# A change to a kernel

A Trainium2 kernel in raw Bass. Each change is traced through the code before it is run; then its result is given, and at the end why.

## The inputs

From the reference program:

~~~python
D_MODEL = 2048
BATCH = 1
SEQ = 512
DEPTH = 1
CTX_LEN = 256
GRID_W = 64
S5_WIDTH = 1024
S5_GROUP = 16
S5_GROUPS = S5_WIDTH // S5_GROUP
S5_STATE = 64
HY_WIDTH = 1024
HY_BANDS = 16
HY_POS_DIM = 1 + 2 * HY_BANDS
HY_HIDDEN = 64
HY_DECAY_TARGET = 1e-2
HY_FAST_PCT = 0.3
HY_SLOW_PCT = 1.5
SHORT_CONV = 3
D_FF = -(-8 * D_MODEL // (3 * 256)) * 256
IN_COLS = S5_WIDTH + 3 * HY_WIDTH + 2 * D_MODEL
N_ADA = 6
EPS = 1e-6
DT_MIN = 1e-3
DT_MAX = 1e-1
kernel_name = "hybrid_s5_hyena_prefix_dit_block"
~~~

The reference program's inputs, by name, type and shape:

~~~text
x: float32 [1, 512, 2048]
c: float32 [1, 2048]
ctx: float32 [1, 256, 2048]
c_ctx: float32 [2048]
w_ada: float32 [1, 2048, 12288]
b_ada: float32 [1, 12288]
norm_mix: float32 [1, 2048]
w_in: float32 [1, 2048, 8192]
s5_a_re: float32 [1, 2, 64, 64]
s5_a_im: float32 [1, 2, 64, 64]
s5_log_dt: float32 [1, 2, 64]
s5_b_re: float32 [1, 2, 64, 64, 16]
s5_b_im: float32 [1, 2, 64, 64, 16]
s5_c_re: float32 [1, 2, 64, 16, 64]
s5_c_im: float32 [1, 2, 64, 16, 64]
s5_d: float32 [1, 1024]
w_glu: float32 [1, 1024, 4096]
hy_conv_w: float32 [1, 3, 3072]
hy_conv_b: float32 [1, 3072]
hy_f1_w: float32 [1, 33, 64]
hy_f1_b: float32 [1, 64]
hy_f1_freq: float32 [1, 64]
hy_f2_w: float32 [1, 64, 64]
hy_f2_b: float32 [1, 64]
hy_f2_freq: float32 [1, 64]
hy_f3_w: float32 [1, 64, 2048]
hy_decay: float32 [1, 2, 1024]
hy_bias: float32 [1, 1024]
w_hy_out: float32 [1, 1024, 2048]
w_out: float32 [1, 2048, 2048]
norm_ffn: float32 [1, 2048]
w_ffn_in: float32 [1, 2048, 11264]
w_ffn_out: float32 [1, 5632, 2048]
norm_f: float32 [2048]
~~~

## The kernel

This version passes the check below. Parts that the changes do not touch are left out, as marked.

~~~python
import math
import numpy as np
import concourse.bass as bass
from concourse import mybir
P = 128
D = 2048
SEQ = 512
CTX = 256
GRID = 64
S5W = 1024
HYW = 1024
STATE = 64
GROUP = 16
HID = 64
# ... lines 15 to 17 left out
EPS = 1e-6
KT = D // P
# ... lines 20 to 25 left out
NCH = NC_CTX + NC_LAT
# ... lines 27 to 48 left out
V_CW, V_CB, V_HB, V_D4, V_NEGT, V_B4, V_SEL, NVEC = 176, 248, 272, 280, 312, 316, 380, 382
# ... lines 50 to 53 left out
MUL, ADD, SUB = ALU.mult, ALU.add, ALU.subtract
# ... lines 55 to 59 left out
class Chain:
    def __init__(self, eng, sem):
        self.eng, self.sem, self.base, self.k = eng, sem, 0, 0
# ... lines 63 to 67 left out
    def link(self, ins):
        self.mark(ins)
# ... lines 70 to 76 stand in the diff
        return nc.alloc_sbuf_tensor_at(name, shape, dt, offset=base + int(off_kb * kb))
    hw_raw = [at(f"hw_raw{s}", o, [P, HU]) for s, o in enumerate((0, 8, 16, 40))]
# ... lines 79 to 81 left out
    vecs = at("vecs", small, [P, NVEC])
# ... lines 83 to 88 left out
    ident = at("ident", o, [P, P]); o += P * 4 / kb
    ones = at("ones", o, [P, P]); o += P * 4 / kb
    pow_at = o
    pow_c = at("pow_c", o, [P, 2, CH + 1, NDQ]); o += 2 * (CH + 1) * NDQ * 4 / kb
# ... lines 93 to 118 stand in the diff
    h_hi = at("h_hi", 62, [P, KT, SEQ], F32R)
    h_lo = at("h_lo", 94, [P, KT, SEQ], F32R)
    hc_hi = at("hc_hi", 126, [P, KT, CTX], F32R)
    hc_lo = at("hc_lo", 142, [P, KT, CTX], F32R)
# ... lines 123 to 169 left out
    xacc = at("xacc", 126, [P, KT, SEQ])
# ... lines 171 to 176 left out
    ps = [nc.alloc_psum_tensor(f"ps{j}", [P, 512], F32) for j in range(8)]
# ... lines 178 to 180 left out
    s5a = at("s5a", 45, [P, 3, NDQ])
    def sem(name):
# ... lines 183 to 188 stand in the diff
    am_used, am_row, am_cmb, ada1_used = (sem(n) for n in
        ("ada_mix_used", "ada_rows_ready", "ada_columns_psum", "ada1_used"))
    s_rsp, s_rs, c_mod, cv_, ch_, cl_ = (sem(n) for n in
        ("rstd_psum", "rstd_ready", "mod_coef_ready", "hc_scaled", "hc_hi_ready", "hc_lo_ready"))
# ... lines 193 to 196 left out
    s_silu = sem("silu_c_ready")
    acc1_red, acc1_mod = sem("ada1_acc_reduced"), sem("ada1_coef_ready")
    s_h1p, s_h1a, s_h1 = sem("filter_psum"), sem("filter_arg"), sem("filter_sin")
    f3_ps, f3_free, s_win, s_tap = sem("f3_psum"), sem("f3_free"), sem("window_ready"), sem("taps_ready")
    s_absd, s_pz = sem("decay_abs"), sem("psum_cleared")
    kf_ps, kf_free = sem("kf_psum"), sem("kf_evac")
    kf_out = [sem(f"kf_stored{j}") for j in range(2)]
    lam_z, lam_s = sem("lam_arg"), sem("lam_sin")
    s_xp, s_sq, s_squ = sem("xp_ready"), sem("square_ready"), sem("square_used")
    s_xpo = [sem(f"xp_stored{g}") for g in range(4)]
    s_var, s_sqrt = sem("var_ready"), sem("sqrt_ready")
    s_ss = sem("sumsq_psum")
    s_cmod, s_hv, s_hh, s_hl = sem("const_ready"), sem("h_scaled"), sem("h_hi_ready"), sem("h_lo_ready")
# ... lines 210 to 227 left out
    yv, yh, yl = sem("Y_ready"), sem("Y_hi_ready"), sem("Y_lo_ready")
    cv_ps, cv_free, ov, oh, ol = (sem(n) for n in ("conv_psum", "conv_free", "hyo_ready", "hyo_hi_ready", "hyo_lo_ready"))
# ... lines 230 to 236 stand in the diff
    fa_free, ft_rd, fh_rd, fl_rd = (sem(n) for n in
        ("ffn_a_free", "ffn_prod_ready", "ffn_hi_ready", "ffn_lo_ready"))
# ... lines 239 to 263 left out
    with nc.Block() as block:
        @block.sync
        def _(sp):
            def x_in(g):
                sp.dma_start(x_raw[:, 4 * g:4 * g + 4, :], x_d[:, 4 * g:4 * g + 4, :]).then_inc(s_x[g], 16)
            def ada_mix(c):
                if c >= 3:
# ... lines 271 to 277 stand in the diff
                sp.dma_start(hw_raw[slot(n)][:, :], w_slice(n)).then_inc(w_ld[slot(n)], 16)
            sp.dma_start(vecs[:, :], vecs_d).then_inc(s_vec, 16)
            sp.dma_start(feats[:, :], feats_d).then_inc(s_filt, 16)
# ... lines 281 to 307 stand in the diff
                weights(n)
            def filter_spectrum(i):
                half, f = i // 4, i % 4
                if i >= 2:
                    sp.wait_ge(pq_ev, i - 1)
# ... lines 313 to 315 left out
            def gates_in(m):
                if m >= 2:
                    sp.wait_ge(m_sum, m - 1)
                sp.dma_start(gT[m % 2][:, :, :], gates_v[:, m].rearrange("g p t -> p g t")).then_inc(gt_in[m % 2], 16)
            sp.wait_ge(y_out, 128)
# ... lines 321 to 326 left out
            for b in range(2):
                sp.wait_ge(g_st[b], 16 * KT)
# ... lines 329 to 335 left out
            def ffn_weights(f):
                n = N_HU + f
                if f == 0:
                    sp.wait_ge(m_sum, KT)
                else:
                    sp.wait_ge(w_used, n - 3)
                sp.dma_start(hw_raw[slot(n)][:, 0:width(n)], ffn_slice(f)).then_inc(w_ld[slot(n)], 16)
# ... lines 343 to 348 left out
            for g in range(8):
                sp.wait_ge(o_rd, 2 * (g + 1))
                sp.dma_start(out_d[2 * g:2 * g + 2].rearrange("k p t -> p k t"),
                             xacc[:, 2 * g:2 * g + 2, :]).then_inc(s_out, 16)
            sp.wait_ge(s_out, 128)
        @block.gpsimd
        def _(pool):
            pool.memset(ones[:, :], 1.0).then_inc(s_cmod, 1)
            pool.dma_start(postab[:, :, :], postab_d).then_inc(s_pos, 16)
            pool.dma_start(c_raw[:, :, :], ctx_d).then_inc(s_ctx, 16)
            for g in range(4):
# ... lines 360 to 368 stand in the diff
            pool.dma_start(s5a[:, :, :], s5a_d).then_inc(s_par, 16)
            pool.dma_start(s5b[:, :, :, :], s5b_d).then_inc(s_bin, 16)
# ... lines 371 to 374 left out
            for half in range(2):
                for b in range(2):
                    pool.wait_ge(u_out[b], 32 * (half + 1))
                for j in range(4):
                    pool.dma_start(U4[32 * j:32 * j + 32, 16 * half:16 * half + 16, :],
                                   u_v[16 * half:16 * half + 16, :, j, :].rearrange("q h i -> h q i")
                                   ).then_inc(u4_in[half], 16)
# ... lines 382 to 386 left out
            for c in range(ST):
                pool.wait_ge(uh_rd, c + 1)
                pool.dma_start(uh_d[c], st_a[:, :]).then_inc(uh_out, 16)
                pool.wait_ge(x0_rd, c + 1)
                pool.dma_start(x0_d[c], st_c[:, :]).then_inc(x0_out, 16)
# ... lines 392 to 401 left out
            def store_y(half):
                pool.wait_ge(y_ev, 16 * half + 16)
                for j in range(4):
                    pool.dma_start(y_v[16 * half:16 * half + 16, :, j, :].rearrange("q h i -> h q i"),
                                   U4[32 * j:32 * j + 32, 16 * half:16 * half + 16, CTX // 4:]).then_inc(y_out, 16)
# ... lines 407 to 410 left out
            pool.dma_start(uh[:, 0:4, :], uh_d[0:4].rearrange("c p t -> p c t")).then_inc(uh_in[0], 16)
            for s in range(2):
                pool.dma_start(tf_raw[:, s, :, :], tabs_d[s].rearrange("p (t k) -> p t k", t=4)).then_inc(tf_in[s], 16)
            store_y(1)
            pool.dma_start(uh[:, 4:8, :], uh_d[4:8].rearrange("c p t -> p c t")).then_inc(uh_in[1], 16)
            for half in range(2):
                pool.dma_start(x0z[:, 4 * half:4 * half + 4, :],
                               x0_d[4 * half:4 * half + 4].rearrange("c p t -> p c t")).then_inc(x0_in[half], 16)
            pool.wait_ge(w_used, N_IN)
            for s in range(2):
                pool.dma_start(tg_raw[:, s, :, :], tabs_d[2 + s].rearrange("p (t k) -> p t k", t=4)).then_inc(tg_in[s], 16)
            pool.wait_ge(pq_ps, 8)
            pool.wait_ge(y_out, 128)
            pool.dma_start(y_st[:, :, :, :], y_d.rearrange("(c p) j i -> p c j i", p=P)).then_inc(y_in, 16)
            pool.wait_ge(pq_ev, 8)
            for r in range(64):
# ... lines 427 to 433 stand in the diff
        def _(act):
# ... lines 435 to 481 stand in the diff
            def h_hi_tile(k):
                act.wait_ge(s_hv, k + 1)
                act.activation(h_hi[:, k, :], x_raw[:, k, :], ACT.Identity, bias=md[:, k, 0:1]).then_inc(s_hh, 1)
# ... lines 485 to 514 stand in the diff
                return ps[u if u < U_K else (6, 0, 1, 2)[u - U_K]]
            def c_bank(u):
                return ps[4 + u // 2][:, CTX * (u % 2):CTX * (u % 2) + CTX] if u < U_K else ps[(7, 4, 5, 3)[u - U_K]][:, 0:CTX]
            def store_u(u):
# ... lines 519 to 523 left out
                act.activation(u_st[b][:, :, 0:CTX // 4], c_bank(u).rearrange("p (i j) -> p j i", j=4),
                               ACT.Copy).then_inc(u_fa, 1)
                act.wait_ge(u_fa, u + 1)
                act.dma_start(u_d[P * u:P * u + P], u_st[b][:, :, :]).then_inc(u_out[b], 16)
            act.wait_ge(s_par, 16)
            act.activation(lt[:, 0, :], s5a[:, 2, :], ACT.Exp).then_inc(lam_s, 1)
            for u in range(U_K, U_H):
# ... lines 531 to 533 left out
                if u == U_K:
# ... lines 535 to 538 left out
                    act.activation(lt[:, 8, :], lt[:, 6, :], ACT.Sin).then_inc(lam_s, 1)
                split_hi(2 * u + 3)
            def chunk_inputs(t):
                act.wait_ge(xs_ps, 2 * t + 2)
                for p in range(2):
                    for d in range(2):
# ... lines 545 to 548 left out
                        else:
                            act.activation(X[:, 0:NC_CTX, :, dq], src[:, NC_CTX - 1::-1, :], ACT.Copy)
                            act.activation(X[:, NC_CTX:NCH, :, dq], src[:, NCH - 1:NC_CTX - 1:-1, :],
                                           ACT.Copy).then_inc(xs_ev, 1)
            def input_matrices(t):
                for d in range(2):
                    act.wait_ge(bl_tr, 2 * t + d + 1)
                    for p in range(2):
                        act.activation(MT[p][d][:, :, :].rearrange("p a b -> p (a b)"), ps[4 + 2 * p + d][:, :],
                                       ACT.Copy).then_inc(mt_rd, 1)
# ... lines 559 to 701 left out
            def ffn_act_hi(g):
                act.wait_ge(ft_rd, g + 1)
                act.activation(a_hi[:, g % QTILES, :], f_t[:, :], ACT.Copy).then_inc(fh_rd, 1)
# ... lines 705 to 727 left out
        def _(dve):
            chain = Chain(dve, dch)
            link, mark = chain.link, chain.mark
            tt, ts, stt = dve.tensor_tensor, dve.tensor_scalar, dve.scalar_tensor_tensor
            def split_lo(n):
                s, w = slot(n), width(n)
                dve.wait_ge(w_hi, n + 1)
                tt(hw_lo[s][:, 0:w], hw_raw[s][:, 0:w], hw_hi[s][:, 0:w].bitcast(F32), SUB).then_inc(w_lo, 1)
# ... lines 736 to 743 left out
            def filter_argument(layer):
                dve.wait_ge(s_h1p, layer + 1)
                link(ts(fh[1][:, :], ps[0][0:HID, :], fpar[:, 2 * layer:2 * layer + 1],
                        fpar[:, 2 * layer + 1:2 * layer + 2], ADD, MUL))
                reduce_angle(fh[0][:, :], karg[:, :], fh[1][:, :], 0.0).then_inc(s_h1a, 1)
            def position(k):
                if k % 4 == 0:
                    dve.wait_ge(s_x[k // 4], 16)
                xk = x_raw[:, k, :].rearrange("p (r c) -> p r c", c=GRID)
                if k < 8:
                    pos = postab[:, k, 0:8].unsqueeze(2).to_broadcast([P, 8, GRID])
                else:
                    pos = postab[:, k - 8, 8:8 + GRID].unsqueeze(1).to_broadcast([P, 8, GRID])
# ... lines 757 to 763 stand in the diff
                if t == 0:
                    link(ins)
                    for c in range(2, 4):
                        ins = dve.memset(w[c][0:1, :], 0.0)
                ins.then_inc(f3_free, 1)
                dve.wait_ge(f3_free, t + 1)
                for half in range(2):
# ... lines 771 to 806 stand in the diff
                link(ins)
                ts(mu[:, c, :], md[:, c, 2:4], 1.0, vecs[:, V_NM + c:V_NM + c + 1], ADD, MUL).then_inc(c_mod, 1)
                dve.wait_ge(c_mod, c + 1)
            def h_scaled(k):
                dve.wait_ge(s_xpo[k // 4], 16)
                stt(x_raw[:, k, :], x_raw[:, k, :], mu[:, k, 0:1], rs_x[:, :], MUL, MUL).then_inc(s_hv, 1)
            def h_lo_tile(k):
# ... lines 814 to 844 stand in the diff
            L = [lt[:, j, :] for j in range(13)]
# ... lines 846 to 1083 left out
            def conv_out(i):
# ... lines 1085 to 1088 left out
                stt(cf[0][:, :], uh[:, i, :], vecs[:, V_HB + i:V_HB + i + 1], ps[6 + i % 2][:, :],
                    MUL, ADD).then_inc(cv_free, 1)
# ... lines 1091 to 1093 left out
                tt(hyo_lo[:, i, :], cf[1][:, :], hyo_hi[:, i, :].bitcast(F32), SUB).then_inc(ol, 1)
# ... lines 1095 to 1100 left out
            for c in range(4):
                dve.wait_ge(ygh, c + 1)
                tt(yg_lo[:, 2 * c:2 * c + 2, :], yg_f[:, 2 * c:2 * c + 2, :],
                   yg_hi[:, 2 * c:2 * c + 2, :].bitcast(F32), SUB).then_inc(ygl, 1)
                conv_out(4 + c)
            def merge(m):
# ... lines 1107 to 1114 left out
                tt(S1[b][:, :], S1[b][:, :], S0[b][:, :], ADD).then_inc(m_sum, 1)
            def merged_lo(m):
                dve.wait_ge(m_hi, m + 1)
                tt(mg_lo[:, m, :], S1[m % 2][:, :], mg_hi[:, m, :].bitcast(F32), SUB).then_inc(m_lo, 1)
# ... lines 1119 to 1137 left out
            def add_square(m):
                link(tt(ct[1][:, :], xacc[:, m, :], xacc[:, m, :], MUL))
# ... lines 1140 to 1146 stand in the diff
                dve.wait_ge(o_free, m + 1)
                add_square(m)
# ... lines 1149 to 1166 left out
            link(stt(mul_f[:, :], mod_x[:, 4 * KT:5 * KT], 1.0, vecs[:, V_NF:V_NF + KT], ADD, MUL))
            split_lo(N_HU + 1)
            residual(KT - 1)
# ... lines 1170 to 1176 stand in the diff
                link(tt(e, c, c, MUL))
                link(tt(e, e, a, MUL))
                link(ts(e, e, -0.5, 1.5, MUL, ADD))
                link(tt(rt[:, 4, :], e, c, MUL))
                for j in range(4):
                    ts(ct[3][:, P * j:P * j + P], ident[:, :], rt[:, 4, j:j + 1], None, MUL).then_inc(s_dg, 1)
                dve.wait_ge(s_rsb, v - 1)
            rstd_tokens(2)
            def scaled(k):
                if k >= 2:
                    dve.wait_ge(s_hl, KT + k - 1)
                stt(ct[1 + k % 2][:, :], xacc[:, k, :], mul_f[:, k:k + 1], ps[6][:, :], MUL, MUL).then_inc(s_hm, 1)
            scaled(0)
            for k in range(KT):
# ... lines 1191 to 1193 left out
                stt(h2_lo[:, k, :], ct[1 + k % 2][:, :], mod_x[:, 3 * KT + k:3 * KT + k + 1],
                    h2_hi[:, k, :].bitcast(F32), ADD, SUB).then_inc(s_hl, 1)
# ... lines 1196 to 1199 left out
            def ffn_product(g, done):
# ... lines 1201 to 1206 left out
                tt(a_lo[:, g % QTILES, :], f_t[:, :], a_hi[:, g % QTILES, :].bitcast(F32), SUB).then_inc(fl_rd, 1)
            def down(q, m):
# ... lines 1209 to 1211 left out
                stt(xacc[:, m, :], ps[4 + m % 2][:, :], mod_x[:, 5 * KT + m:5 * KT + m + 1], xacc[:, m, :],
                    MUL, ADD).then_inc(fd_free, 1)
# ... lines 1214 to 1252 left out
            for m in range(KT):
                stt(xacc[:, m, :], xacc[:, m, :], vecs[:, V_NO + m:V_NO + m + 1], ps[6][:, :], MUL, MUL).then_inc(o_rd, 1)
        @block.tensor
        def _(pe):
            mm = pe.matmul
            def product(out, wh, wl, xh, xl, nk, first=True, last=True):
                for k in range(nk):
                    mm(out, wh(k), xh(k), start=first and k == 0, stop=False)
                    mm(out, wh(k), xl(k), start=False, stop=False)
                    ins = mm(out, wl(k), xh(k), start=False, stop=last and k == nk - 1)
                return ins
            def w_tile(t, k0=0):
                return lambda k: t[:, (k0 + k) * P:(k0 + k + 1) * P]
# ... lines 1266 to 1280 stand in the diff
                    pe.wait_ge(s_h1, 2)
# ... lines 1282 to 1290 stand in the diff
                    pe.wait_ge(c_mod, c - 1)
                for j in range(KT):
                    g = j % 4
                    ins = mm(ps[6 + c % 2][32 * g:32 * g + 2, 0:2 * P], silu_c[:, j, :],
                             ada[c % 3][:, j, :, :].rearrange("p s m -> p (s m)"), start=j < 4, stop=j >= KT - 4,
                             skip_group_check=True, tile_position=(0, 32 * g))
                ins.then_inc(am_used, 1)
            def mix_columns(c):
                pe.wait_ge(am_row, c + 1)
                for v in range(2):
                    ins = mm(ps[6 + c % 2][:, 2 * P + 2 * v:2 * P + 2 * v + 2], arow[c % 2][:, P * v:P * v + P],
# ... lines 1302 to 1345 stand in the diff
                pe.wait_ge(s_hl, k + 1)
                pe.wait_ge(cl_, k + 1)
                for u in range(U_K):
                    c = slice((U_K * (k % 2) + u) * P, (U_K * (k % 2) + u + 1) * P)
                    wh, wl = hw_hi[s][:, c], hw_lo[s][:, c]
                    for j, (w, xt, ct_) in enumerate(((wh, h_hi, hc_hi), (wh, h_lo, hc_lo), (wl, h_hi, hc_hi))):
                        s0, s1 = k == 0 and j == 0, k == KT - 1 and j == 2
                        mm(ps[u][:, :], w, xt[:, k, :], start=s0, stop=s1)
                        ins = mm(ps[4 + u // 2][:, CTX * (u % 2):CTX * (u % 2) + CTX], w, ct_[:, k, :],
                                 start=s0 and u % 2 == 0, stop=s1, skip_group_check=True)
                if k % 2:
# ... lines 1357 to 1366 stand in the diff
                for j in range(8):
                    ins = mm(bank[:, 400 + 8 * (g % 2) + j:401 + 8 * (g % 2) + j], accm[g % 2][:, P * j:P * j + P],
                             ones[:, 0:1], start=True, stop=True)
# ... lines 1370 to 1409 left out
            def chunk_inputs(t):
# ... lines 1411 to 1414 left out
                for p in range(2):
                    q = 2 * t + p
                    for d in range(2):
                        for ri in range(2):
                            c0 = NCH * (2 * d + ri)
# ... lines 1420 to 1434 left out
            def taps(t):
                for d in range(2):
                    pe.wait_ge(cl_rd[d], t + 1)
                pe.wait_ge(bb_rd, t + 1)
                if t:
                    pe.wait_ge(tl_a, t)
                    pe.wait_ge(tl_d, t)
                jobs = [(1, 0, 256, 1), (0, 224, 256, 0), (0, 256, 480, 1)]
                for p in range(2):
                    for n, (d, c0, c1, i0) in enumerate(jobs):
                        for ri in range(2):
                            rhs = CL[t % 2][d][:, p, ri, i0:i0 + (c1 - c0) // 32, :].rearrange("p m h -> p (m h)")
                            ins = mm(ps[4 + 2 * p][:, c0:c1], BB[d][:, p, ri, :, :].rearrange("p a b -> p (a b)"),
                                     rhs, start=n == 0 and ri == 0, stop=ri == 1 and n == 2, skip_group_check=True)
                    ins.then_inc(l_ps, 1)
# ... lines 1450 to 1469 left out
            def transpose_u(n, banks):
                half, t = n // 4, n % 4
# ... lines 1472 to 1553 left out
            def rstd_tokens(v):
# ... lines 1555 to 1558 left out
                for j in range(4):
                    pe.wait_ge(s_dg, 6 + 4 * (v - 2) + j + 1)
# ... lines 1561 to 1600 left out
def tables():
    f32 = np.float32
    quarter = D // 4
    omega = (f32(10000.0) ** (-np.arange(quarter, dtype=f32) / f32(quarter))).astype(f32)
    rows = (np.arange(SEQ // GRID, dtype=f32)[None, :] * omega[:, None]).astype(f32)
    cols = (np.arange(GRID, dtype=f32)[None, :] * omega[:, None]).astype(f32)
    pos_r = np.concatenate([np.sin(rows), np.cos(rows)]).reshape(8, P, SEQ // GRID)
    pos_c = np.concatenate([np.sin(cols), np.cos(cols)]).reshape(8, P, GRID)
    postab = np.ascontiguousarray(np.concatenate([pos_r, pos_c], axis=2).transpose(1, 0, 2)).astype(f32)
    pos = np.arange(SEQ, dtype=f32)
    t = (pos / f32(SEQ - 1)).astype(f32)
    w = (f32(2.0 * math.pi) * pos / f32(SEQ)).astype(f32)
# ... lines 1613 to 1630 stand in the diff
        return cont(w.reshape(r // P, P, c // P, P).transpose(2, 1, 0, 3).reshape(c // P, P, r))
    def by_channel(v):
        return v.reshape(-1, P).T
# ... lines 1634 to 1654 left out
    vecs = cont(np.concatenate([
# ... lines 1656 to 1662 left out
    def modes(re, im, perm):
        v = np.stack([re, im]).transpose(perm)
        v = v.reshape(2, 2, NPAIR, 2, STATE, GROUP).transpose(3, 4, 1, 2, 0, 5)
        return cont(v.reshape(P, NDQ, 2, GROUP))
    ada = a["w_ada"][0].reshape(KT, P, 6 * D)
# ... lines 1668 to 1673 stand in the diff
        "x": cont(a["x"][0].T.reshape(KT, P, SEQ).transpose(1, 0, 2)),
# ... lines 1675 to 1684 stand in the diff
    for name, v in data.items():
# ... lines 1686 to 1698 left out
~~~

## The check

Each version is built for the chip and then run in the instruction-level simulator with its race detector on. The run must end, and the outputs must be finite and agree with the reference within bounds. A version can fail by a data race, a semaphore race, a deadlock, NaN or inf, wrong values, a read of memory that it has not written, or a refusal by the build. The simulator fills memory that was never written with NaN and refuses most reads of bytes that still belong to an earlier tile.

## Change 1, to the kernel above

~~~diff
--- before.py
+++ after.py
@@ -70,7 +70,7 @@
         self.wait()
 def block_kernel(nc, vecs_d, w_ac_d, w_ar_d, w_in_d, w_glu_d, w_hy_d, w_out_d, w_fi_d, w_fo_d, x_d, ctx_d,
                  s5a_d, s5b_d, s5c_d, f1w_d, f2w_d, f3w_d, fpar_d, decay_d, feats_d, postab_d,
-                 tabs_d, ident_d, out_d, xp_d, gates_d, kf_d, u_d, y_d, uh_d, x0_d):
+                 tabs_d, tabk_d, ident_d, out_d, xp_d, gates_d, kf_d, u_d, y_d, uh_d, x0_d):
     kb = 1024
     base = (nc.sbuf_base + 63) // 64 * 64
     def at(name, off_kb, shape, dt=F32):
@@ -93,26 +93,28 @@
     lam8 = at("lam8", o, [P, 2, 2, NDQ]); o += 4 * NDQ * 4 / kb
     f_c = at("f_c", o, [P, 2, NDQ]); o += 2 * NDQ * 4 / kb
     assert o <= 57.5, o
-    tab_f = [at("tab_f0", 166, [P, 4, 512]), at("tab_f1", 158, [P, 4, 512])]
+    tab_f = [at(f"tab_f{c}", 158 + 4 * c, [P, 4, 256]) for c in range(2)]
     decay = at("decay", 166, [P, 2 * HYW])
     ada = [at(f"ada_mix{j}", (24, 174, 190)[j], [P, KT, 2, P]) for j in range(3)]
     kfs = [at(f"kf_st{j}", 40 + 4 * j, [P, 2, 512]) for j in range(2)]
+    kf_odd = [at(f"kf_odd{j}", 8 + 2 * j, [P, 512]) for j in range(2)]
     win = [[at(f"window{j}{c}", (62, 40)[j] + 2 * c, [P, 512]) for c in range(4)] for j in range(2)]
-    f3w = at("f3w", 70, [P, 2 * HYW])
+    f3w = at("f3w", 70, [P, HYW])
     taps_s = at("taps_sum", 78, [P, 4, HYW])
     x_raw = at("x_raw", 94, [P, KT, SEQ])
     taps_d = at("taps_dif", 126, [P, 4, HYW])
     c_raw = at("c_raw", 142, [P, KT, CTX])
-    fh = [at(f"fh{j}", 2 * j, [HID, SEQ]) for j in range(4)]
+    fh = [at(f"fh{j}", 2 * j, [HID if j < 3 else P, SEQ]) for j in range(4)]
     feats = at("feats", 8, [POSD, SEQ])
     f1w = at("f1w", 10, [POSD, HID])
     f2w = at("f2w", 10.25, [HID, HID])
     fpar = at("fpar", 10.5, [HID, 4])
     karg = at("angle_turns", 22, [HID, SEQ])
     postab = at("postab", 12, [P, 8, 8 + GRID])
-    dg = at("rstd_diag", 16, [P, 6, P])
+    dg = at("rstd_diag", 0, [P, 6, P])
+    ssr = at("square_rows", 20, [P, SEQ + CTX])
     rt6 = at("rstd_mix", 207, [P, 6, 6])
-    sqr = [at(f"sqr{j}", 57.5 + 2 * j, [P, 512]) for j in range(2)]
+    sqr = [at(f"sqr{j}", (57.5, 2, 16, 18)[j], [P, 512]) for j in range(4)]
     rs_x = at("rstd_x", 57.5, [P, SEQ])
     rs_c = at("rstd_ctx", 59.5, [P, CTX])
     arow = [at("ada_row0", 60.5, [P, 2 * P]), at("ada_row1", 206, [P, 2 * P])]
@@ -183,6 +185,7 @@
         return nc.alloc_semaphore(name)
     s_vec, s_par, s_filt, s_dec, s_f3w, s_ctx = (sem(n) for n in
         ("vec_loaded", "s5a_loaded", "filter_loaded", "decay_loaded", "f3w_loaded", "ctx_loaded"))
+    s_id, s_row = sem("ident_loaded"), sem("square_rows_ready")
     s_x, s_tabf = [sem(f"x_loaded{g}") for g in range(4)], [sem(f"tabf_loaded{c}") for c in range(2)]
     s_pos = sem("postab_loaded")
     am_in = [sem(f"ada_mix_loaded{j}") for j in range(3)]
@@ -230,7 +233,6 @@
     gt_in = [sem(f"gates_loaded{j}") for j in range(2)]
     m_sg, m_free, m_sum, m_hi, m_lo = (sem(n) for n in
         ("glu_sigmoid", "merge_free", "merged_ready", "merged_hi_ready", "merged_lo_ready"))
-    xa_in = [sem(f"xacc_loaded{j}") for j in range(4)]
     o_free = sem("out_free")
     s_acc = sem("acc_ready")
     s_hm, s_dg, s_rsb = sem("h2_scaled"), sem("rstd_diagonal"), sem("rstd_broadcast")
@@ -271,7 +273,7 @@
                     sp.wait_ge(am_used, c - 2)
                 sp.dma_start(ada[c % 3][:, :, :, :].rearrange("p j s m -> p (j s m)"), w_ac_d[c]).then_inc(am_in[c % 3], 16)
             def tab_in(c):
-                sp.dma_start(tab_f[c][:, :, :], tabs_d[c].rearrange("p (t k) -> p t k", t=4)).then_inc(s_tabf[c], 16)
+                sp.dma_start(tab_f[c][:, :, :], tabk_d[c].rearrange("p (t k) -> p t k", t=4)).then_inc(s_tabf[c], 16)
             def weights(n):
                 if n >= 3:
                     sp.wait_ge(w_used, n - 2)
@@ -281,27 +283,25 @@
             sp.dma_start(f1w[:, :], f1w_d).then_inc(s_filt, 16)
             sp.dma_start(f2w[:, :], f2w_d).then_inc(s_filt, 16)
             sp.dma_start(fpar[:, :], fpar_d).then_inc(s_filt, 16)
+            sp.dma_start(decay[:, :], decay_d.to_broadcast([P, 2 * HYW])).then_inc(s_dec, 16)
+            sp.dma_start(f3w[:, :], f3w_d).then_inc(s_f3w, 16)
+            ada_mix(0)
             x_in(0)
             x_in(1)
-            sp.dma_start(decay[:, :], decay_d.to_broadcast([P, 2 * HYW])).then_inc(s_dec, 16)
+            ada_mix(1)
             x_in(2)
             x_in(3)
-            sp.dma_start(f3w[0:HID, :], f3w_d).then_inc(s_f3w, 16)
-            sp.dma_start(ident[:, :], ident_d).then_inc(s_vec, 16)
-            for c in range(3):
+            tab_in(1)
+            sp.dma_start(ident[:, :], ident_d).then_inc(s_id, 16)
+            ada_mix(2)
+            tab_in(0)
+            for c in range(3, 11):
                 ada_mix(c)
-            tab_in(1)
-            ada_mix(3)
-            sp.wait_ge(s_win, 16)
-            tab_in(0)
-            ada_mix(4)
             sp.wait_ge(s_rs, 2)
-            sp.wait_ge(f3_ps, 4)
-            for c in range(5, 8):
-                weights(c - 5)
+            for c in range(11, 14):
+                weights(c - 11)
                 ada_mix(c)
-            for c in range(8, 15):
-                ada_mix(c)
+            ada_mix(14)
             weights(3)
             ada_mix(15)
             for n in range(4, N_IN):
@@ -360,9 +360,10 @@
                 pool.wait_ge(s_xp, 4 * g + 4)
                 pool.dma_start(xp_d[:, 4 * g:4 * g + 4, :], x_raw[:, 4 * g:4 * g + 4, :]).then_inc(s_xpo[g], 16)
             for st in range(8):
-                f, cs = st % 4, 1 - st // 4
+                cs, f, half = 1 - st // 4, st // 2 % 2, st % 2
                 pool.wait_ge(kf_free, st + 1)
-                pool.dma_start(kf_d[f, cs], kfs[st % 2][:, :, :].rearrange("p h c -> p (h c)")).then_inc(kf_out[st % 2], 16)
+                pool.dma_start(kf_d[f::2, cs, :, 512 * half:512 * half + 512].rearrange("g p c -> p g c"),
+                               kfs[st % 2][:, :, :]).then_inc(kf_out[st % 2], 16)
             for j in range(2):
                 pool.wait_ge(kf_out[j], 64)
             pool.wait_ge(am_used, KT)
@@ -427,7 +428,7 @@
                 ada_in(r)
             pool.wait_ge(w_used, H_OUT)
             for g in range(4):
-                pool.dma_start(xacc[:, 4 * g:4 * g + 4, :], xp_d[:, 4 * g:4 * g + 4, :]).then_inc(xa_in[g], 16)
+                pool.dma_start(xacc[:, 4 * g:4 * g + 4, :], xp_d[:, 4 * g:4 * g + 4, :]).then_inc(s_x[g], 16)
             for r in range(64, 128):
                 ada_in(r)
         @block.scalar
@@ -435,47 +436,36 @@
             def split_hi(n):
                 act.wait_ge(w_ld[slot(n)], 16 * loads[n])
                 act.activation(hw_hi[slot(n)][:, 0:width(n)], hw_raw[slot(n)][:, 0:width(n)], ACT.Copy).then_inc(w_hi, 1)
-            act.wait_ge(s_vec, 32)
+            act.wait_ge(s_vec, 16)
             act.activation(silu_c[:, :, 0], vecs[:, V_C:V_C + KT], ACT.Silu)
             act.activation(silu_c[:, :, 1], vecs[:, V_CC:V_CC + KT], ACT.Silu).then_inc(s_silu, 1)
             def filter_sin(layer):
                 act.wait_ge(s_h1a, layer + 1)
-                act.activation(fh[2 + layer][:, :], fh[0][:, :], ACT.Sin).then_inc(s_h1, 1)
+                for r in range(layer + 1):
+                    ins = act.activation(fh[2 + layer][HID * r:HID * r + HID, :], fh[0][:, :], ACT.Sin)
+                ins.then_inc(s_h1, 1)
             def square(k):
-                if k >= 2:
-                    act.wait_ge(s_squ, k - 1)
-                if k < KT:
-                    act.wait_ge(s_xp, k + 1)
-                    act.activation(sqr[k % 2][:, :], x_raw[:, k, :], ACT.Square).then_inc(s_sq, 1)
+                if k >= 4:
+                    act.wait_ge(s_squ, k - 3)
+                if k >= KT:
+                    act.wait_ge(s_xp, k - KT + 1)
+                    act.activation(sqr[k % 4][:, :], x_raw[:, k - KT, :], ACT.Square).then_inc(s_sq, 1)
                 else:
-                    if k == KT:
+                    if k == 0:
                         act.wait_ge(s_ctx, 16)
-                    act.activation(sqr[k % 2][:, 0:CTX], c_raw[:, k - KT, :], ACT.Square).then_inc(s_sq, 1)
+                    act.activation(sqr[k % 4][:, 0:CTX], c_raw[:, k, :], ACT.Square).then_inc(s_sq, 1)
             def windows(t):
-                if t == 0:
-                    act.wait_ge(s_absd, 1)
                 if t >= 2:
                     act.wait_ge(s_tap, t - 1)
                 for c in range(4):
                     act.activation(win[t % 2][c][:, :], decay[:, 512 * c:512 * c + 512], ACT.Exp,
                                    scale=vecs[:, V_NEGT + t:V_NEGT + t + 1]).then_inc(s_win, 1)
+            act.wait_ge(s_dec, 16)
+            act.activation(decay[:, :], decay[:, :], ACT.Abs).then_inc(s_absd, 1)
             filter_sin(0)
-            for k in range(4):
-                square(k)
+            act.wait_ge(s_absd, 1)
+            windows(0)
             filter_sin(1)
-            for k in range(4, KT):
-                square(k)
-            windows(0)
-            for k in range(KT, 2 * KT):
-                square(k)
-            windows(1)
-            act.wait_ge(s_var, 1)
-            act.activation(rt6[:, 2, :], rt6[:, 1, :], ACT.Sqrt).then_inc(s_sqrt, 1)
-            windows(2)
-            act.wait_ge(s_rsp, 1)
-            act.activation(rs_x[:, :], ps[5][:, :], ACT.Copy).then_inc(s_rs, 1)
-            act.activation(rs_c[:, :], ps[4][:, 0:CTX], ACT.Copy).then_inc(s_rs, 1)
-            windows(3)
             def ada_rows(c):
                 act.wait_ge(am_used, c + 1)
                 act.activation(arow[c % 2][:, :], ps[6 + c % 2][:, 0:2 * P], ACT.Copy).then_inc(am_row, 1)
@@ -485,30 +475,44 @@
             def hc_hi_tile(k):
                 act.wait_ge(cv_, k + 1)
                 act.activation(hc_hi[:, k, :], c_raw[:, k, :], ACT.Identity, bias=md[:, k, 1:2]).then_inc(ch_, 1)
+            windows(1)
+            for k in range(8):
+                square(k)
             ada_rows(0)
+            windows(2)
+            for k in range(8, KT):
+                square(k)
             ada_rows(1)
+            windows(3)
+            ada_rows(2)
+            ada_rows(3)
             for st in range(8):
-                act.wait_ge(kf_ps, st + 1)
-                if st == 0:
-                    act.wait_ge(s_tap, 4)
-                if st >= 2:
-                    act.wait_ge(kf_out[st % 2], 16 * (st // 2))
-                for half in range(2):
-                    ins = act.activation(kfs[st % 2][:, half, :], ps[2 * (st % 2) + half][:, :], ACT.Copy)
-                ins.then_inc(kf_free, 1)
-                h_hi_tile(st)
-                if st >= 4:
-                    hc_hi_tile(2 * st - 8)
-                    hc_hi_tile(2 * st - 7)
-                if st >= 5:
-                    split_hi(st - 5)
-                ada_rows(st + 2)
+                if st < 4:
+                    for k in range(KT + 4 * st, KT + 4 * st + 4):
+                        square(k)
+                if st == 3:
+                    act.wait_ge(s_squ, 2 * KT)
+                    act.activation(ssr[:, 0:SEQ], ps[4][:, :], ACT.Copy)
+                    act.activation(ssr[:, SEQ:SEQ + CTX], ps[5][:, 0:CTX], ACT.Copy).then_inc(s_row, 1)
+                ada_rows(4 + st)
+                if st == 4:
+                    act.wait_ge(s_var, 1)
+                    act.activation(rt6[:, 2, :], rt6[:, 1, :], ACT.Sqrt).then_inc(s_sqrt, 1)
+                if st == 5:
+                    act.wait_ge(s_rsp, 1)
+                    act.activation(rs_x[:, :], ps[5][:, :], ACT.Copy).then_inc(s_rs, 1)
+                    act.activation(rs_c[:, :], ps[4][:, 0:CTX], ACT.Copy).then_inc(s_rs, 1)
+                if st >= 6:
+                    h_hi_tile(st - 6)
+                    hc_hi_tile(st - 6)
+            for n in range(3):
+                split_hi(n)
             for k in range(KT):
-                if k < 8:
-                    h_hi_tile(8 + k)
-                    hc_hi_tile(8 + k)
-                if k < 6:
-                    ada_rows(10 + k)
+                if k < 4:
+                    ada_rows(12 + k)
+                if k < KT - 2:
+                    h_hi_tile(k + 2)
+                    hc_hi_tile(k + 2)
                 if k >= 2 and k % 2 == 0:
                     split_hi(k // 2 + 2)
             def x_bank(u):
@@ -757,7 +761,7 @@
                 tt(xk, xk, pos, ADD).then_inc(s_xp, 1)
             def taps(t):
                 w = win[t % 2]
-                dve.wait_ge(f3_ps, t + 1)
+                dve.wait_ge(f3_ps, 2 * t + 2)
                 dve.wait_ge(s_win, 4 * t + 4)
                 for c in range(4):
                     ins = tt(w[c][:, :], ps[c][:, :], w[c][:, :], MUL)
@@ -771,36 +775,13 @@
                     tt(taps_s[:, t, 512 * half:512 * half + 512], w[half][:, :], w[2 + half][:, :], ADD)
                     ins = tt(taps_d[:, t, 512 * half:512 * half + 512], w[half][:, :], w[2 + half][:, :], SUB)
                 ins.then_inc(s_tap, 1)
-            for j in range(2):
-                ins = dve.memset(ps[6 + j][:, 0:2 * P], 0.0)
+            for j in range(4):
+                ins = dve.memset(ps[4 + j][:, :], 0.0)
             ins.then_inc(s_pz, 1)
             dve.wait_ge(s_filt, 64)
-            filter_argument(0)
+            for layer in range(2):
+                filter_argument(layer)
             dve.wait_ge(s_pos, 16)
-            for k in range(4):
-                position(k)
-            filter_argument(1)
-            dve.wait_ge(s_dec, 16)
-            for c in range(4):
-                ins = stt(decay[:, 512 * c:512 * c + 512], decay[:, 512 * c:512 * c + 512], -1.0,
-                          decay[:, 512 * c:512 * c + 512], MUL, ALU.max)
-            ins.then_inc(s_absd, 1)
-            for k in range(4, KT):
-                position(k)
-            taps(0)
-            a, b, c, e, r = (rt6[:, j, :] for j in range(5))
-            dve.wait_ge(s_squ, 2 * KT)
-            link(ts(a, ps[4][:, 0:6], 1.0 / D, EPS, MUL, ADD))
-            dve.reciprocal(b, a).then_inc(s_var, 1)
-            dve.wait_ge(s_sqrt, 1)
-            link(tt(e, c, c, MUL))
-            link(tt(e, e, a, MUL))
-            link(ts(e, e, -0.5, 1.5, MUL, ADD))
-            link(tt(r, e, c, MUL))
-            for j in range(6):
-                ts(dg[:, j, :], ident[:, :], rt6[:, 4, j:j + 1], None, MUL).then_inc(s_dg, 1)
-            for t in range(1, 4):
-                taps(t)
             def mix_coefficients(c):
                 dve.wait_ge(am_cmb, c + 1)
                 ins = tt(md[:, c, :], ps[6 + c % 2][:, 2 * P:2 * P + 4], vecs[:, V_B4 + 4 * c:V_B4 + 4 * c + 4], ADD)
@@ -814,31 +795,65 @@
                 dve.wait_ge(s_hh, k + 1)
                 stt(h_lo[:, k, :], x_raw[:, k, :], md[:, k, 0:1], h_hi[:, k, :].bitcast(F32), ADD, SUB).then_inc(s_hl, 1)
             def hc_scaled(k):
+                if k == 0:
+                    dve.wait_ge(s_squ, KT)
                 stt(c_raw[:, k, :], c_raw[:, k, :], mu[:, k, 1:2], rs_c[:, :], MUL, MUL).then_inc(cv_, 1)
             def hc_lo_tile(k):
                 dve.wait_ge(ch_, k + 1)
                 stt(hc_lo[:, k, :], c_raw[:, k, :], md[:, k, 1:2], hc_hi[:, k, :].bitcast(F32), ADD, SUB).then_inc(cl_, 1)
-            dve.wait_ge(s_rs, 2)
+            def block(k):
+                h_scaled(k)
+                hc_scaled(k)
+                h_lo_tile(k)
+                hc_lo_tile(k)
+            def filter_fold(st):
+                b = st % 2
+                dve.wait_ge(kf_ps, st + 1)
+                if st >= 2:
+                    dve.wait_ge(kf_out[b], 16 * (st // 2))
+                even, odd = ps[2 * b][:, :], kf_odd[b][:, :]
+                cos = st >= 4
+                link(dve.tensor_copy(odd, ps[2 * b + 1][:, :]))
+                tt(kfs[b][:, 0, :], even, odd, ADD)
+                tt(kfs[b][:, 1, :], even if cos else odd, odd if cos else even, SUB).then_inc(kf_free, 1)
+            taps(0)
+            taps(1)
+            mix_coefficients(0)
+            taps(2)
+            mix_coefficients(1)
+            taps(3)
+            mix_coefficients(2)
+            a, b, c, e, r = (rt6[:, j, :] for j in range(5))
             for st in range(8):
-                mix_coefficients(st)
-                h_scaled(st)
-                if st >= 4:
-                    dve.wait_ge(kf_ps, 4)
-                    hc_scaled(2 * st - 8)
-                    hc_scaled(2 * st - 7)
-                h_lo_tile(st)
-                if st >= 4:
-                    hc_lo_tile(2 * st - 8)
-                    hc_lo_tile(2 * st - 7)
-                if st >= 5:
-                    split_lo(st - 5)
+                if st < 4:
+                    for k in range(4 * st, 4 * st + 4):
+                        position(k)
+                if st == 4:
+                    dve.wait_ge(s_ss, 1)
+                    link(ts(a, ps[4][:, 0:6], 1.0 / D, EPS, MUL, ADD))
+                    dve.reciprocal(b, a).then_inc(s_var, 1)
+                filter_fold(st)
+                mix_coefficients(3 + st)
+                if st == 4:
+                    dve.wait_ge(s_sqrt, 1)
+                    link(tt(e, c, c, MUL))
+                    link(tt(e, e, a, MUL))
+                    link(ts(e, e, -0.5, 1.5, MUL, ADD))
+                    link(tt(r, e, c, MUL))
+                    dve.wait_ge(s_id, 16)
+                    for j in range(6):
+                        ts(dg[:, j, :], ident[:, :], rt6[:, 4, j:j + 1], None, MUL).then_inc(s_dg, 1)
+                if st == 6:
+                    dve.wait_ge(s_rs, 2)
+                if st >= 6:
+                    block(st - 6)
+            for n in range(3):
+                split_lo(n)
             for k in range(KT):
-                if k < 8:
-                    mix_coefficients(8 + k)
-                    h_scaled(8 + k)
-                    hc_scaled(8 + k)
-                    h_lo_tile(8 + k)
-                    hc_lo_tile(8 + k)
+                if k < 5:
+                    mix_coefficients(11 + k)
+                if k < KT - 2:
+                    block(k + 2)
                 if k >= 2 and k % 2 == 0:
                     split_lo(k // 2 + 2)
             a_re, a_im = s5a[:, 0, :], s5a[:, 1, :]
@@ -1140,7 +1155,7 @@
                 link(tt(ct[0][:, :], ct[0][:, :], ct[1][:, :], ADD))
             def residual(m):
                 if m % 4 == 0:
-                    dve.wait_ge(xa_in[m // 4], 16)
+                    dve.wait_ge(s_x[m // 4], 32)
                 dve.wait_ge(w_used, H_OUT + 2 * m + 2)
                 stt(xacc[:, m, :], ps[6 + m % 2][:, :], mod_x[:, 2 * KT + m:2 * KT + m + 1], xacc[:, m, :],
                     MUL, ADD).then_inc(o_free, 1)
@@ -1170,7 +1185,7 @@
             dve.sem_inc(s_acc, 1)
             def rstd_tokens(v):
                 a, b, c, e = (rt[:, j, :] for j in range(4))
-                dve.wait_ge(s_ss, v - 1)
+                dve.wait_ge(s_ss, v)
                 link(ts(a, ps[6][:, 0:4], 1.0 / D, EPS, MUL, ADD))
                 dve.reciprocal(b, a).then_inc(s_var, 1)
                 dve.wait_ge(s_sqrt, v)
@@ -1266,15 +1281,11 @@
             def x_tile(t):
                 return lambda k: t[:, k, :]
             pe.wait_ge(s_cmod, 1)
-            pe.wait_ge(s_silu, 1)
-            pe.wait_ge(s_vec, 32)
             def sums(k):
                 pe.wait_ge(s_sq, k + 1)
-                c0, n = (0, 4) if k < KT else (4, 2)
-                for j in range(n):
-                    ins = mm(ps[4][:, c0 + j:c0 + j + 1], sqr[k % 2][:, P * j:P * j + P], ones[:, 0:1],
-                             start=k == 0 and j == 0, stop=k % KT == KT - 1, skip_group_check=True)
-                ins.then_inc(s_squ, 1)
+                bank, w = (5, CTX) if k < KT else (4, SEQ)
+                mm(ps[bank][32 * (k % 4):32 * (k % 4) + 1, 0:w], ones[:, 0:1], sqr[k % 4][:, 0:w], start=k % KT < 4,
+                   stop=k % KT >= KT - 4, skip_group_check=True, tile_position=(0, 32 * (k % 4))).then_inc(s_squ, 1)
             def taps(t):
                 if t == 0:
                     pe.wait_ge(s_f3w, 16)
@@ -1282,9 +1293,11 @@
                 else:
                     pe.wait_ge(f3_free, t)
                 for c in range(4):
-                    ins = mm(ps[c][:, :], fh[3][:, P * t:P * t + P], f3w[0:HID, 512 * c:512 * c + 512],
-                             start=True, stop=True)
-                ins.then_inc(f3_ps, 1)
+                    r = slice(HID * (c % 2), HID * (c % 2) + HID)
+                    ins = mm(ps[c][:, :], fh[3][r, P * t:P * t + P], f3w[r, 512 * (c // 2):512 * (c // 2) + 512],
+                             start=True, stop=True, tile_position=(HID * (c % 2), 0))
+                    if c >= 2:
+                        ins.then_inc(f3_ps, 1)
             def ada_mix(c):
                 pe.wait_ge(am_in[c % 3], 16 * (c // 3 + 1))
                 if c >= 2:
@@ -1302,44 +1315,55 @@
                              vecs[:, V_SEL:V_SEL + 2], start=True, stop=True)
                 ins.then_inc(am_cmb, 1)
             def spectrum_of_filter(st):
-                f, cs = st % 4, 1 - st // 4
+                cs, f, half = 1 - st // 4, st // 2 % 2, st % 2
                 if st % 4 == 0:
                     pe.wait_ge(s_tabf[cs], 16)
                 if st >= 2:
                     pe.wait_ge(kf_free, st - 1)
-                for half in range(2):
-                    for t in range(4):
-                        ins = mm(ps[2 * (st % 2) + half][:, :], tab_f[cs][:, t, P * f:P * f + P],
-                                 (taps_s, taps_d)[cs][:, t, 512 * half:512 * half + 512], start=t == 0, stop=t == 3)
+                for t in range(4):
+                    ins = mm(ps[2 * (st % 2) + t // 2][:, :], tab_f[cs][:, t, P * f:P * f + P],
+                             (taps_s, taps_d)[cs][:, t, 512 * half:512 * half + 512], start=t % 2 == 0, stop=t % 2 == 1)
                 ins.then_inc(kf_ps, 1)
-            pe.wait_ge(s_pz, 1)
             pe.wait_ge(s_filt, 64)
             mm(ps[0][0:HID, :], f1w[:, :], feats[:, :], start=True, stop=True).then_inc(s_h1p, 1)
             pe.wait_ge(s_h1, 1)
             mm(ps[0][0:HID, :], f2w[:, :], fh[2][:, :], start=True, stop=True).then_inc(s_h1p, 1)
-            for k in range(KT):
+            taps(0)
+            pe.wait_ge(s_pz, 1)
+            pe.wait_ge(s_silu, 1)
+            ada_mix(0)
+            taps(1)
+            for k in range(8):
                 sums(k)
-            taps(0)
-            for k in range(KT, 2 * KT):
-                sums(k)
-            taps(1)
-            for j in range(6):
-                pe.wait_ge(s_dg, j + 1)
-                out = ps[5][:, P * j:P * j + P] if j < 4 else ps[4][:, P * (j - 4):P * (j - 4) + P]
-                ins = mm(out, ones[:, :], dg[:, j, :], start=True, stop=True)
-            ins.then_inc(s_rsp, 1)
-            ada_mix(0)
-            taps(2)
             mix_columns(0)
             ada_mix(1)
+            taps(2)
+            for k in range(8, KT):
+                sums(k)
+            mix_columns(1)
+            ada_mix(2)
             taps(3)
-            mix_columns(1)
+            mix_columns(2)
+            ada_mix(3)
             pe.wait_ge(s_tap, 4)
             for st in range(8):
+                if st == 4:
+                    pe.wait_ge(s_row, 1)
+                    for j in range(6):
+                        ins = mm(ps[4][:, j:j + 1], ssr[:, P * j:P * j + P], vecs[:, V_SEL:V_SEL + 1], start=True, stop=True)
+                    ins.then_inc(s_ss, 1)
                 spectrum_of_filter(st)
-                if st:
-                    mix_columns(st + 1)
-                ada_mix(st + 2)
+                mix_columns(3 + st)
+                if st < 4:
+                    for k in range(KT + 4 * st, KT + 4 * st + 4):
+                        sums(k)
+                ada_mix(4 + st)
+                if st == 5:
+                    for j in range(6):
+                        pe.wait_ge(s_dg, j + 1)
+                        out = ps[5][:, P * j:P * j + P] if j < 4 else ps[4][:, P * (j - 4):P * (j - 4) + P]
+                        ins = mm(out, ones[:, :], dg[:, j, :], start=True, stop=True)
+                    ins.then_inc(s_rsp, 1)
             def units_by_k(k):
                 n, s = k // 2, slot(k // 2)
                 pe.wait_ge(w_lo, n + 1)
@@ -1357,10 +1381,10 @@
                     ins.then_inc(w_used, 1)
             pe.wait_ge(kf_free, 8)
             for k in range(KT):
-                if k < 7:
-                    mix_columns(9 + k)
-                if k < 6:
-                    ada_mix(10 + k)
+                if k < 5:
+                    mix_columns(11 + k)
+                if k < 4:
+                    ada_mix(12 + k)
                 units_by_k(k)
             def ada_columns(g, bank):
                 pe.wait_ge(ada1_used, 16 * (g + 1))
@@ -1613,18 +1637,22 @@
     bands = np.linspace(1e-4, BANDS - 1, BANDS).astype(f32)
     ang = (w[:, None] * bands).astype(f32)
     feats = np.concatenate([t[:, None], np.cos(ang), -np.sin(ang)], axis=1).astype(f32)
-    negt = np.ascontiguousarray((-t).reshape(4, P).T)
+    parity = np.concatenate([np.arange(0, SEQ, 2), np.arange(1, SEQ, 2)])
+    feats, negt = feats[parity], np.ascontiguousarray((-t)[parity].reshape(4, P).T)
     theta = np.pi * (2 * np.arange(SEQ) + 1)[:, None] * np.arange(SEQ)[None, :] / (2 * SEQ)
     cos, sin = np.cos(theta), np.sin(theta)
     def tiled(m):
-        return m.reshape(4, P, SEQ).transpose(1, 0, 2).reshape(P, 4 * SEQ)
+        return m.reshape(4, P, -1).transpose(1, 0, 2).reshape(P, -1)
+    tabk = np.stack([tiled(m.T[parity, :SEQ // 2]) for m in (cos, sin)]).astype(f32)
+    mirror = np.concatenate([np.arange(SEQ // 2), np.arange(SEQ - 1, SEQ // 2 - 1, -1)])
+    cos, sin = cos[mirror], sin[mirror]
     tabs = np.stack([tiled(cos.T), tiled(sin.T), tiled(cos / SEQ), tiled(sin / SEQ)]).astype(f32)
-    return postab, np.ascontiguousarray(feats.T), negt, tabs, np.eye(P, dtype=f32)
+    return postab, np.ascontiguousarray(feats.T), negt, tabs, tabk, np.eye(P, dtype=f32)
 def kernel(**inputs):
     import concourse.bacc as bacc
     from concourse.bass_utils import run_bass_kernel_spmd
     a = {k: np.asarray(v) for k, v in inputs.items()}
-    postab, feats, negt, tabs, ident = tables()
+    postab, feats, negt, tabs, tabk, ident = tables()
     cont = np.ascontiguousarray
     def units(w):
         r, c = w.shape
@@ -1668,6 +1696,7 @@
     mix = ada[:, :, :2 * D].reshape(KT, P, 2, KT, P)
     w_ac = cont(mix.transpose(3, 1, 0, 2, 4).reshape(KT, P, 2 * D))
     w_ar = cont(a["w_ada"][0][:, N_ADA0 * P:].reshape(KT, P, 8, 1024).transpose(2, 0, 1, 3).reshape(8 * KT, P, 1024))
+    f3w = a["hy_f3_w"][0].reshape(HID, 2, 2, 512).transpose(2, 0, 1, 3).reshape(P, HYW)
     data = {
         "vecs": vecs, "w_ac": w_ac, "w_ar": w_ar, "w_in": w_in, "w_glu": w_glu,
         "w_hy": units(a["w_hy_out"][0]), "w_out": units(a["w_out"][0]), "w_fi": w_fi, "w_fo": w_fo,
@@ -1675,10 +1704,10 @@
         "ctx": cont(a["ctx"][0].T.reshape(KT, P, CTX).transpose(1, 0, 2)),
         "s5a": s5a, "s5b": modes(a["s5_b_re"][0], a["s5_b_im"][0], (0, 1, 2, 3, 4)),
         "s5c": modes(a["s5_c_re"][0], a["s5_c_im"][0], (0, 1, 2, 4, 3)),
-        "f1w": cont(a["hy_f1_w"][0]), "f2w": cont(a["hy_f2_w"][0]), "f3w": cont(a["hy_f3_w"][0]),
+        "f1w": cont(a["hy_f1_w"][0]), "f2w": cont(a["hy_f2_w"][0]), "f3w": cont(f3w),
         "fpar": cont(np.stack([a["hy_f1_b"][0], a["hy_f1_freq"][0], a["hy_f2_b"][0], a["hy_f2_freq"][0]], axis=1)),
         "decay": cont(a["hy_decay"][0].reshape(1, 2 * HYW)),
-        "feats": feats, "postab": postab, "tabs": tabs, "ident": ident,
+        "feats": feats, "postab": postab, "tabs": tabs, "tabk": tabk, "ident": ident,
     }
     nc = bacc.Bacc("TRN2", target_bir_lowering=False, num_devices=1)
     arrays, args = {}, []
~~~

### Trace

1. The diff, hunk by hunk.
 - Arguments: `tabk_d` is added.
 - SBUF: `tab_f` becomes two 4 KiB tiles at 158 and 162; `kf_odd` at 8 and 10; `f3w` is [P, HYW] at 70; `fh[3]` has 128 partitions at 6; `dg` moves to 0; `ssr` is at 20; `sqr` has four tiles at 57.5, 2, 16, 18.
 - Semaphores: `s_id` and `s_row` are new; `xa_in` goes and `s_x` is reused with target 32.
 - sync: the load order changes.
 - gpsimd: `kf_d` is stored by (cs, f, half).
 - scalar: Abs of `decay`, doubled Sin, ctx squares before x squares, new interleave.
 - vector: four bank memsets, `filter_fold`, `block`, new interleave.
 - tensor: `sums` gives rows of banks 5 and 4; `taps` uses row tiles; half-length filter spectrum.
 - host: parity order, `tabk`, mirrored tables, packed `f3w`.

2. Is the half-length spectrum right? `tabk` is cos.T[parity, :256], tiled to [P, 4*256]; tiles t=0,1 hold even positions and t=2,3 odd ones. `ps[2*(st%2)+t//2]` gives even in bank 2b and odd in bank 2b+1. With theta = pi(2k+1)n/1024, replacing k by 511-k gives pi*n - theta. Cos then becomes (-1)^n cos, so the mirror is even-odd, matching `even - odd` for cos. Sin becomes -(-1)^n sin, so the mirror is odd-even, matching `odd - even`. `cs = 1 - st//4`: st<4 is sin, st>=4 is cos, and `cos = st >= 4` agrees. `mirror` orders rows 0..255 and then 511..256, so block f+2 holds 511-(128f+p), and `kf_d[f::2]` writes blocks f and f+2. The forward and inverse tables are both permuted by `cos[mirror]`. The mathematics closes.

3. `filter_fold` operands: the copy reads PSUM bank 2b+1 only. The two tensor_tensors read `even` from PSUM and `odd` from SBUF, so one PSUM input each, as the Trainium skill's PSUM page requires. `link` on the copy waits before the reads. The `kf_odd` rewrite at st+2 is preceded by later waits on the same engine, and PE only rewrites the banks after `kf_free`. The first ADD carries no increment; `kf_free` is on the second, and vector is strict FIFO in order.

4. `kf_out` counts: store st waits `kf_free >= st+1` and increments `kf_out[st%2]`. At st=2 vector waits for 16, at st=6 for 48 with only the fourth use after it. Four stores each give 64, the final wait.

5. Does `dg` at 0..3 KiB overlay live data? It covers `fh[0]` and `fh[1]`, and also `sqr[1]` at 2..4 (bytes 2..3 KiB). `sqr[1]`'s last read is sums(29). `dg` is written at st==4 after `s_sqrt`, which follows `s_ss`, which follows `s_row`, which follows `s_squ >= 32`. Closed. `sqr[1]` overlays `fh[1]`, written by vector's filter_argument and read by `reduce_angle`; square(1) runs after filter_sin(1), hence after `s_h1a >= 2`. Closed. `sqr[2]` and `sqr[3]` sit at 16..20. `postab` at 12 is 8*72*4 = 2304 bytes, ending at 14.25. `karg` at 22..24 overlaps `ssr` at 20..23; ssr is written long after the angles. `kf_odd` at 8..12 covers `feats`, `f1w`, `f2w`, `fpar`, whose readers precede `kf_ps`. But hw_raw0 is at 0, hw_raw1 at 8, hw_raw2 at 16.

6. Weights landing in those slots: `weights(0)` is issued after `s_rs >= 2`, which is at scalar st==5. hw_raw0 spans 0..4 KiB, over `dg`; `s_rs` follows `s_rsp`, which follows all `dg` matmuls. hw_raw1 at 8..12 covers `kf_odd`, which vector writes and reads through st=7. What orders `weights(1)` behind filter_fold(6) and (7)? sync goes: `s_rs>=2`, `weights(0)`, `ada_mix(11)`, `weights(1)`, `ada_mix(12)`, `weights(2)`, `ada_mix(13)`. `ada_mix(11)` waits `am_used >= 9` (c-2). `am_used` 9 means PE's ada_mix(8), which is at st=4: already past when `s_rsp` fires at the end of st=5. So ada_mix(11) passes and `weights(1)` follows with no wait of its own (n<3).

7. Follow that in time. `s_rsp` is signalled after PE's ada_mix(9) at st=5. Scalar's `s_rs` copies then run, and sync issues `weights(0)`, `ada_mix(11)` and `weights(1)`. On vector, filter_fold(6) waits for `kf_ps >= 7`, and `kf_odd[0]` at 8..10 KiB is written by it; filter_fold(7) uses 10..12 KiB. Vector's `dve.wait_ge(s_rs, 2)` stands after fold(6) and before block(0), while fold(7) comes after that. Nothing sync waits on depends on fold(6) or fold(7): neither `am_used >= 9` nor `s_rs >= 2` does. Fold 7 follows h_scaled(0), which itself needs `s_rs`, so fold 7 is always later than `s_rs`.

8. Could another wait close it? Does slot(1) really map to hw_raw1? The `slot` body is left out. `hw_raw` has four slots at 0, 8, 16, 40; `weights(n)` waits `w_used >= n-2` for n>=3, a three-slot rotation, so the first three n take three distinct slots. If slot 3 at 40 were used it would collide with `kfs` at 40..48, and the old kernel loaded weights(0..2) while `kfs` was in use. So 0..2 are 0, 8, 16, and one of them covers 8..12 within loads 0..2. In every assignment one of the first three loads writes over either `kf_odd` or `kfs`. Even the latest, `weights(2)`, waits only on `ada_mix(12)`'s `am_used >= 10`, which is PE's ada_mix(9), issued before `s_rsp`. Each such write is a DMA on sync, and the Trainium skill orders a DMA against an engine only through semaphores. The suspicion does not close.

9. What the old order had: `sp.wait_ge(f3_ps, 4)` guarded the low addresses against the filter network, and no scratch of the fold lived at 8..12 KiB. The new `kf_odd` extends the lifetime of that region past `s_rs`. On the affected bytes both accesses are writes, the DMA's weights and vector's copy, with vector's reads as well.

10. Remaining places. `taps` on PE: row tiles 0 and 64 write different banks c, so no shared bank; `f3_ps` rises twice per t and vector waits `2t+2`. `f3w` packing puts columns 512*(c//2) at partitions 64*(c%2), which selects original block c = 2*(c//2)+c%2, matching `transpose(2, 0, 1, 3)`. `fh[3]` is filled on both halves by the doubled Sin, with the increment on the second.
 `sums`: rows 0, 32, 64, 96 of a zeroed bank, `start` for the first four, one per quadrant; `V_SEL` combines these rows, every other row being zero from the memset before `s_pz`.
 `s_ss`: one increment here, so the later `rstd_tokens` wait of v instead of v-1 matches.
 `s_x[g]`: 16 then 32, the second DMA well after the first's wait.

11. h_hi_tile(0) and (1) at 62..66 KiB run at st 6 and 7 over finished windows; `taps_s` at 78 is first reached by h_hi(8), whose `s_hv` follows fold(7) on vector, after the last `kf_ps`. hc_hi at 126 covers `taps_d`, last read at st=3. Both close.

12. Forecast: the mathematics and counts hold, but the weight DMA into 8 KiB upward is ordered only after `s_rs >= 2`, while filter_fold(6) and filter_fold(7) still write and read `kf_odd` there. Fold 7 always lies after `s_rs`, so the pair is unordered on every schedule. A race detector should report it first; wrong weights would be the consequence.

Verdict before the run: it fails with a data race (chance of passing: 10 in 100).

### Result

The version deadlocked.

~~~text
DeadlockException: Deadlock detected!
simulate(): machine quiescent with 27 timeline(s) still parked — deadlock:
  Core 0: PL waits for DVE, DVE waits for PL.
  Core 0: PL is stuck at I-1355 (DMACopy, kernel.py:361): xp_ready (Sem156) is 12 and must be >= 1
~~~

## Trying a fix

The pool queue is stuck in its store of `x_raw`. `xp_ready` at 12 means positions 0 to 11 are done; the fourth store, g = 3, needs 16. The printed `>= 1` does not match any target of `4 * g + 4` and is read as cut or normalised. Vector has passed `position` for st 0 to 2 and stands in `filter_fold(2)`, where the change's new wait needs `kf_out[0]` at 16. Pool's first `kf_d` store supplies that, but only after all four x stores. Positions 12 to 15 follow fold 2, which closes the cycle. Pool must issue store st before x group st + 1, matching vector's order; one merged loop does so. Separately, steps 6 to 8 found `weights(1)` unordered with `kf_odd`; a `kf_free` wait mends that.

~~~diff
--- before.py
+++ after.py
@@ -299,4 +299,5 @@
                 ada_mix(c)
             sp.wait_ge(s_rs, 2)
+            sp.wait_ge(kf_free, 8)
             for c in range(11, 14):
                 weights(c - 11)
@@ -357,8 +358,8 @@
             pool.dma_start(postab[:, :, :], postab_d).then_inc(s_pos, 16)
             pool.dma_start(c_raw[:, :, :], ctx_d).then_inc(s_ctx, 16)
-            for g in range(4):
-                pool.wait_ge(s_xp, 4 * g + 4)
-                pool.dma_start(xp_d[:, 4 * g:4 * g + 4, :], x_raw[:, 4 * g:4 * g + 4, :]).then_inc(s_xpo[g], 16)
             for st in range(8):
+                if st < 4:
+                    pool.wait_ge(s_xp, 4 * st + 4)
+                    pool.dma_start(xp_d[:, 4 * st:4 * st + 4, :], x_raw[:, 4 * st:4 * st + 4, :]).then_inc(s_xpo[st], 16)
                 cs, f, half = 1 - st // 4, st // 2 % 2, st % 2
                 pool.wait_ge(kf_free, st + 1)
~~~

Fold 2 now needs only store 0, which follows x group 0 and fold 0; later folds follow the same pattern. The new sync wait needs folds through 7, and PE reaches those with ada loads up to 10, all issued earlier, so it adds no cycle. It places the weights behind the last use of `kf_odd`. The risk is a further race or wrong value that the deadlock hid, most likely in left-out addresses or in the new tables. Chance of passing: 72 in 100.

The patched version stopped with an error in the simulator.

~~~text
RuntimeError: Attempt to update semaphore #108 x_loaded0 in software dma but it must start at 0 and instead its value is 16
~~~

### A second try, on top of the first

The deadlock is gone, so the first try's cause and pool order were right; a fault it hid now shows. The message names `x_loaded0`, which is `s_x[0]`, at 16 when a software DMA first updates it. That 16 comes from `x_in(0)`, issued by sync. The change removed `xa_in` and gave the pool's reload of `xacc` the increment `s_x[g]`, with vector waiting for 32. Software DMA needs a semaphore that starts at 0 at its first use, and all four groups share the slip. `s_xpo[g]` was counted only by pool stores, one each, from 0; repeated pool counting is already done with `kf_out`. The reload therefore brings it from 16 to 32, after vector's `h_scaled` waits. This needs no new semaphore, which restoring `xa_in` would.

~~~diff
--- before.py
+++ after.py
@@ -430,5 +430,5 @@
             pool.wait_ge(w_used, H_OUT)
             for g in range(4):
-                pool.dma_start(xacc[:, 4 * g:4 * g + 4, :], xp_d[:, 4 * g:4 * g + 4, :]).then_inc(s_x[g], 16)
+                pool.dma_start(xacc[:, 4 * g:4 * g + 4, :], xp_d[:, 4 * g:4 * g + 4, :]).then_inc(s_xpo[g], 16)
             for r in range(64, 128):
                 ada_in(r)
@@ -1157,5 +1157,5 @@
             def residual(m):
                 if m % 4 == 0:
-                    dve.wait_ge(s_x[m // 4], 32)
+                    dve.wait_ge(s_xpo[m // 4], 32)
                 dve.wait_ge(w_used, H_OUT + 2 * m + 2)
                 stt(xacc[:, m, :], ps[6 + m % 2][:, :], mod_x[:, 2 * KT + m:2 * KT + m + 1], xacc[:, m, :],
~~~

Each `s_xpo[g]` now counts pool DMAs only: 16 for the store, 32 for the reload, and the wait of 32 covers both. The reload follows `w_used` at `H_OUT`, long after the waits for 16, so the counts cannot mix. The remaining risk is a use of `s_xpo` in a left-out line, or wrong values near the end that neither run has reached. Chance of passing: 84 in 100.

The patched version passed the check.

The run confirms the deadlock cure and `s_xpo[g]` as the reload's semaphore, in the simulator, not on a chip. The `kf_free` wait, never tested alone, rests on the left-out `slot`. It also holds `ada_mix(11)`, which writes `ada[2]` at 190 KiB and does not touch `kf_odd`; whether `weights(0)` touches it depends on `slot`. "Pool must issue store st before x group st + 1" is too strong: for this cycle, store 0 ahead of group 3's wait would do.

## Why change 1 failed

A queue stops at its own wait, whatever stands behind it; the rule comes from the code. Before change 1, vector issued every `position(k)` without waiting for a kf store, and scalar evacuated to `kfs`, so Pool's order did no harm. On a chip the cycle would hang too: the Trainium skill's page on hangs lists unsatisfiable semaphore waits (not run on a chip).

The second fault has its own rule: the Trainium skill's DMA page asks for a dedicated semaphore that is 0 at first DMA use. The message applies this to the first update by a software DMA: `s_x[g]` was 0 at sync's load but 16 at Pool's reload. `xa_in`, counted by Pool's reload in the printed lines, met it before the change.

The trace in hindsight. Step 4 went wrong. It says "At st=2 vector waits for 16" and checks the totals, assuming that Pool would get to store 0. Comparing Pool's earlier waits with vector's program up to that point shows the gap. Step 4 also skips the wait for 32 at `st` = 4.

Step 10 passed `s_x[g]` as "16 then 32, the second DMA well after the first's wait". The counts hold, but it did not ask which queue issues each DMA: the first comes from sync, the second from Pool.

Step 12 ranks the `kf_odd` overlap first, but the cycle at `st` = 2 comes before the first weight load, so that fault could not be met first. Steps 6 to 8 are right that no printed wait holds `weights(1)` or `weights(2)` behind `filter_fold(7)`. Which of the first three loads lands at 8 KiB depends on the left-out `slot`. The patched version waits for `kf_free` there, and no run that got past the deadlock left that wait out, so the race was neither shown nor ruled out.

To carry over. When a change spreads a producer through a loop that also waits on a DMA store, list the issuing queue's earlier waits and check that each can be met by what the producer has issued when it reaches that wait; a correct final count does not show it. When a semaphore is reused for another DMA, check as well which queue issues each one, and that the first software DMA to update it finds it at 0.
